# A change to a kernel

A Trainium2 kernel in raw Bass. Each change is traced through the code before it is run; then its result is given, and at the end why.

## The inputs

From the reference program:

~~~python
D_MODEL = 2048
BATCH = 1
SEQ = 256
DEPTH = 2
DEC_BATCH = 8
DEC_SEQ = 8
PAST_LEN = 2048
PAGE_SIZE = 128
N_MIXERS = 2
N_RET_LAYERS = (DEPTH + 1) // 2
N_CONV_LAYERS = DEPTH // 2
N_META = 16
RET_HEADS = 8
RET_DK = D_MODEL // RET_HEADS
RET_DV = 2 * RET_DK
RET_QK = RET_HEADS * RET_DK
RET_V = RET_HEADS * RET_DV
CHUNK = 128
CONV_WIDTH = 3
CONV_E = D_MODEL
ROPE_BASE = 10000.0
LN_EPS = 1e-5
GN_EPS = 1e-6
DEEPNORM_ALPHA = (2.0 * DEPTH) ** 0.25
DEEPNORM_BETA = (8.0 * DEPTH) ** -0.25
kernel_name = "retnet_shortconv_hybrid_step"
_drawn_inputs = setup_inputs
def setup_inputs(seed: int = 0) -> dict:
    key = jax.random.key(seed)
    ks = jax.random.split(key, 13)
    f32 = jnp.float32
    x_prompt = jax.random.normal(ks[0], (BATCH, SEQ, D_MODEL), f32)
    x_sample = jax.random.normal(ks[1], (DEC_BATCH, DEC_SEQ, D_MODEL), f32)
    gam = 1.0 - np.exp2(-5.0 - np.arange(RET_HEADS, dtype=np.float32))
    s_scale = jnp.asarray((1.0 / (1.0 - gam)) ** 0.5, f32)[None, None, :, None, None]
    state_ret = jax.random.normal(ks[2], (N_RET_LAYERS, DEC_BATCH, RET_HEADS, RET_DK, RET_DV), f32) * s_scale
    state_conv = jax.random.normal(ks[3], (N_CONV_LAYERS, DEC_BATCH, CONV_WIDTH - 1, CONV_E), f32)
    meta = jax.random.normal(ks[4], (N_META, D_MODEL), f32)
    w_ret_in = jax.random.normal(ks[5], (N_RET_LAYERS, D_MODEL, 2 * RET_QK + 2 * RET_V), f32) * D_MODEL ** -0.5
    w_ret_out = (jax.random.normal(ks[6], (N_RET_LAYERS, RET_V, D_MODEL), f32)
                 * (2.0 / (RET_V + D_MODEL)) ** 0.5 * DEEPNORM_BETA)
    w_conv_in = jax.random.normal(ks[7], (N_CONV_LAYERS, D_MODEL, 4 * CONV_E), f32) * D_MODEL ** -0.5
    conv_w = jax.random.normal(ks[8], (N_CONV_LAYERS, CONV_WIDTH, CONV_E), f32) * CONV_WIDTH ** -0.5
    w_conv_out = (jax.random.normal(ks[9], (N_CONV_LAYERS, CONV_E, D_MODEL), f32)
                  * (2.0 / (CONV_E + D_MODEL)) ** 0.5 * DEEPNORM_BETA)
    ln_g = 1.0 + 0.02 * jax.random.normal(ks[10], (DEPTH, D_MODEL), f32)
    ln_b = 0.02 * jax.random.normal(ks[11], (DEPTH, D_MODEL), f32)
    return {"x_prompt": x_prompt, "x_sample": x_sample, "state_ret": state_ret, "state_conv": state_conv,
            "meta": meta, "w_ret_in": w_ret_in, "w_ret_out": w_ret_out, "w_conv_in": w_conv_in,
            "conv_w": conv_w, "w_conv_out": w_conv_out, "ln_g": ln_g, "ln_b": ln_b}
def setup_inputs(seed=0):
    import zlib
    import numpy as np
    out = dict(_drawn_inputs(seed))
    spreads = {}
    factors = {}
    for name, (base, spread) in spreads.items():
        noise = np.random.default_rng([zlib.crc32(name.encode()), seed]).standard_normal(out[name].shape)
        drawn = base * np.exp(spread * noise) if base else spread * noise
        out[name] = __import__('jax').numpy.asarray(drawn.astype(out[name].dtype))
    for name, factor in factors.items():
        out[name] = (out[name] * factor).astype(out[name].dtype)
    return out
~~~

## The kernel

This version passes the check below. Parts that the changes do not touch are left out, as marked.

~~~python
import math
from contextlib import ExitStack
import numpy as np
import concourse.bass as bass
from concourse import mybir
F32 = mybir.dt.float32
F32R = mybir.dt.float32r
ALU = mybir.AluOpType
ACT = mybir.ActivationFunctionType
P = 128
D = 2048
KT = D // P
SEQ, META, NB, DSEQ, PAST = 256, 16, 8, 8, 2048
NSAMP = NB * DSEQ
PROMPT = META + SEQ
# ... lines 16 to 18 left out
N = T - CUT
NOUT = N - (WIDTH - 1)
NP_ = PROMPT - CUT
HEADS, DK, DV = 8, 256, 512
DKB, DVB = DK // P, DV // P
# ... lines 24 to 35 left out
CPH = 32
RAW = 4
SPL = 2
NE = KT
CPE = 8
HEAD_CH = HEADS * CPH
# ... lines 42 to 56 stand in the diff
KV_CONV = {(2, 0): 0, (2, 5): 1, (3, 2): 2, (3, 7): 3}
KU_CONV = {(2, 1): 0, (2, 2): 1, (2, 3): 2, (2, 4): 3, (2, 6): 4, (2, 7): 5, (3, 0): 6, (3, 1): 7,
           (3, 3): 8, (3, 4): 9, (3, 5): 10, (3, 6): 11, (4, 0): 12, (4, 1): 13, (4, 2): 14, (4, 3): 15}
PLAIN = 5
KS_AT = {17: (0, 1, 2), 18: (3, 4, 5), 19: (6, 7), 20: (8, 9), 21: (10, 11)}
# ... lines 62 to 64 left out
def due(table, i, first=False, last=False):
    own = [(0, table[i])] if i in table and not last else []
    return own + ([(1, table[i + CPH])] if i + CPH in table and not first else [])
class Count:
    def __init__(self, sem, per=1, credit=0):
        self.sem, self.per, self.credit = sem, per, credit
    def at(self, r, j=1, back=0):
        return r * self.per + (j + self.credit - back * self.per)
def hybrid_step(nc, x_t, w_head, w_conv, w_cout, s_in, tables, trig, consts, lnp, cw, cs_in,
                y_t, s_prompt, s_out, cs_out):
    ctx = ExitStack()
    with ctx:
        def sb(name, shape, dt=F32):
            return ctx.enter_context(nc.sbuf_tensor(name, [P] + shape, dt))
        def count(name, per=1, credit=0):
            return Count(ctx.enter_context(nc.semaphore(name)), per, credit)
        xh, xl = sb("x_hi", [KT, T + 2], F32R), sb("x_lo", [KT, T + 2], F32R)
        acc = sb("residual", [KT, T])
# ... lines 83 to 86 left out
        lnt = sb("ln_params", [2, 2, KT])
        bank_p = [ctx.enter_context(nc.psum_tensor(f"proj{i}", [P, 512], F32)) for i in range(2)]
        bank_q = ctx.enter_context(nc.psum_tensor("qs", [P, 512], F32))
        bank_r = [ctx.enter_context(nc.psum_tensor(f"side{i}", [P, 512], F32)) for i in range(5)]
# ... lines 91 to 97 left out
        def rb(name, shape, dt=F32):
            return ret.enter_context(nc.sbuf_tensor(name, [P] + shape, dt))
# ... lines 100 to 120 left out
        z_hi = qkz[:, 0:DVB * N].rearrange("p (d n) -> p d n", d=DVB)
        z_lo = qkz[:, DVB * N:2 * DVB * N].rearrange("p (d n) -> p d n", d=DVB)
# ... lines 123 to 155 left out
        p_dve = count("proj_read_dve", 20, 2)
# ... lines 157 to 186 left out
        n_x, n_sq = norms("centred", TURN), norms("squared", TURN)
        n_qs, n_qp = norms("square_added", TURN, TURN), norms("square_multiplied")
# ... lines 189 to 199 left out
        def sums_read(n, k):
            return (p_dve.sem, p_dve.at(HEADS - 1, 5 + k)) if n == 0 else (o_read.sem, k + 1)
        def square_used(n, k):
            return (n_qs[n].sem, n_qs[n].at(0, k + 1)) if k < SQS[n] else (n_qp[n].sem, k + 1 - SQS[n])
        def blk(k, n=0):
            c = slice(META if n else CUT, T)
            return acc[:, k, c] if isinstance(k, int) else acc[:, bass.ds(k, 1), c].rearrange("p a n -> p (a n)")
        def cols(ap, n):
            return ap[:, 2 * n:N]
        def conv_done(j, i):
            return j * CPE + (HEAD_CH + SPL + i + 1)
# ... lines 211 to 216 stand in the diff
        def _(sp):
            def load_chunk(base, r, per, i, src):
                sp.wait_ge(w_l.sem, r * per + (base + i + 1))
                sp.dma_start(w_raw[:, i % RAW, :], src).then_inc(w_in[i % RAW].sem, 16)
            for c in range(XC):
                cs = slice(c * KT // XC, (c + 1) * KT // XC)
# ... lines 223 to 237 left out
            def head_loads(h, first):
                for i in range(first, CPH):
# ... lines 240 to 244 left out
                    for n in KS_AT.get(i, ()):
                        stack_rows(n, k_hi, k_lo, 0, k_st, k_ps, ks_in, kp_in)
                    for n in VS_AT.get(i, ()):
# ... lines 248 to 258 left out
            with sp.Fori(0, NE) as j:
                for i in range(CPE):
# ... lines 261 to 271 left out
        def _(pool):
# ... lines 273 to 285 left out
            def store(h, b, back=0):
                pool.wait_ge(s_new.sem, s_new.at(h, 8 * (b // 4) + 4 + b % 4 + 1, back))
                pool.sem_inc(passed.sem, 1)
                pool.dma_start(s_out[b, h - back], sb_[:, b % 4, :, :]).then_inc(sb_out[b % 4].sem, 16)
            def reload(h, b, back=0):
                pool.wait_ge(sb_out[b % 4].sem, sb_out[b % 4].at(h, 16 * (b // 4 + 1), back))
# ... lines 292 to 301 left out
            def add_sum(n, k):
# ... lines 303 to 307 left out
                pool.tensor_tensor(dst, src, blk(k, n), ALU.add).then_inc(n_su[n].sem, 1)
            def add_square(n, slot, made, before):
                pool.wait_ge(n_sq[n].sem, made)
                pool.wait_ge(n_qs[n].sem, before)
                s = cols(ln_qs, n)
                pool.tensor_tensor(s, s, cols(ln_x[:, slot], n), ALU.add).then_inc(n_qs[n].sem, 1)
# ... lines 314 to 367 left out
            with pool.Fori(3, OUT_CH // 4 - 1) as j:
                for i in range(TURN):
                    add_square(1, i, n_sq[1].at(j, i - 5, 1), n_qs[1].at(j, i - 6, 1))
                for e in range(2):
# ... lines 372 to 374 left out
                    pool.tensor_tensor(s, s, blk(2 * j + e, 1), ALU.add).then_inc(n_su[1].sem, 1)
# ... lines 376 to 385 left out
        def _(act):
            def round_chunk(base, r, per, i):
                rounds = per // RAW
                first = base // RAW
                act.wait_ge(w_in[i % RAW].sem, r * (16 * rounds) + 16 * (first + i // RAW + 1))
                act.wait_ge(w_hu.sem, r * per + (base + i + 1))
                act.wait_ge(w_l.sem, r * per + (base + i + 1 - SPL + RAW))
                act.copy(w_hi[:, i % SPL, :], w_raw[:, i % RAW, :]).then_inc(w_h.sem, 1)
# ... lines 394 to 402 left out
            def first_mean():
                act.wait_ge(n_first[1].sem, 1)
                act.activation(cols(ln_c, 1), bank_q[:, 2:N], ACT.Copy, scale=float(KT // FIRST)).then_inc(n_c[1].sem, 1)
# ... lines 406 to 409 left out
            def square(n, slot, made):
                act.wait_ge(n_x[n].sem, made)
                x = cols(ln_x[:, slot], n)
                act.activation(x, x, ACT.Square).then_inc(n_sq[n].sem, 1)
            def head(h, first, last=False):
# ... lines 415 to 421 left out
                def z_round(*js):
                    for j in js:
                        act.wait_ge(z_f.sem, z_f.at(h, j + 1))
                        act.copy(z_hi[:, j, :], tmp[:, j % 2, 0:N]).then_inc(z_h.sem, 1)
                def side(i):
# ... lines 427 to 439 left out
                    if 10 <= i <= 16 and i % 2 == 0:
                        g = 4 + (i - 10) // 2
                        act.wait_ge(w_lu.sem, w_lu.at(h, 2 * g + 2))
                        act.copy(v_t[:, g - 4, :], bank_p[g % 2][:, 0:T]).then_inc(p_act.sem, 1)
# ... lines 444 to 456 left out
                    if i == 17:
                        for m in range(3):
                            rows = KEY[m][1]
                            act.wait_ge(vt_done.sem, vt_done.at(h, m + 1))
                            act.copy(v_hi[0:rows, m, :], bank_r[m][0:rows, :]).then_inc(vn_h.sem, 1)
                    if 18 <= i <= 24 and i % 2 == 0:
                        g = 8 + (i - 18) // 2
                        act.wait_ge(w_lu.sem, w_lu.at(h, 2 * g + 2))
                        act.activation(gate[:, g - 8, :], bank_p[g % 2][:, 0:N], ACT.Silu).then_inc(p_act.sem, 1)
# ... lines 466 to 476 left out
                for i in range(CPH):
                    if i > 1 and i - 1 not in EARLY or i == 1 and not first:
                        round_chunk(0, h, CPH, i)
                    if i in EARLY:
                        round_chunk(0, h, CPH, i + 1)
                    side(i)
                    for t in QS_AT.get(i, ()):
                        s_round(t)
                    if last and i == 25:
                        act.wait_ge(ln_in.sem, 16)
                        act.copy(xh[:, :, T:T + 2], lnt[:, :, 0, :].rearrange("p a k -> p k a")).then_inc(gx_h.sem, 1)
                    if last and i >= 26:
                        gained_hi(i - 26)
                round_chunk(0, h, CPH, CPH)
                if last:
# ... lines 492 to 499 left out
            def norm(first):
                act.activation(gate_touch[:, :], gate_touch[:, :], ACT.Sqrt).then_inc(gate_set.sem, 1)
                for k in range(first, KT):
                    square(1, k % TURN, k + 1)
                act.wait_ge(n_mean[1].sem, 1)
                act.copy(cols(ln_m, 1), bank_r[0][:, 2:N]).then_inc(n_m[1].sem, 1)
# ... lines 506 to 517 left out
            def z_gate(j):
                act.wait_ge(c_n.sem, c_n.at(j, 3))
                act.activation(z_sb[:, :], t_z[:, 0:NOUT], ACT.Silu, bias=gb[:, 2, 1:2]).then_inc(c_z.sem, 1)
            def block_bias(j):
                act.wait_ge(n_s[0].sem, n_s[0].at(j))
# ... lines 523 to 536 stand in the diff
                        act.wait_ge(n_mean[0].sem, 1)
                        act.activation(ln_m[:, :], bank_r[0][:, 0:N], ACT.Copy, scale=-1.0).then_inc(n_m[0].sem, 1)
                        gain_bias(0, 0, bank_p[0], N, 2)
                    if i == 4:
                        act.activation(gate_touch[:, :], gate_touch[:, :], ACT.Sqrt).then_inc(gate_set.sem, 1)
                        gain_bias(0, 1, bank_p[1], N, 3)
                    if i == 6:
                        std(0)
                        act.activation(gate_touch[:, :], gate_touch[:, :], ACT.Silu).then_inc(gate_set.sem, 1)
# ... lines 546 to 560 stand in the diff
                    if i == 3:
                        gain_bias(j, 0, bank_p[0], N, 2)
                    if i == 4:
                        gain_bias(j, 1, bank_p[1], N, 3)
                        c_bias(j)
                    if i == 5:
                        block_bias(j)
                    if i == 6:
# ... lines 569 to 574 stand in the diff
            conv(1, conv_first_end)
            for j in range(2, PLAIN):
                conv(j)
            with act.Fori(PLAIN, NE) as j:
# ... lines 579 to 585 stand in the diff
                        for q in range(TURN):
                            square(1, q, n_x[1].at(j, q - 5, 1))
            for j in range(3):
                out_chunks(j)
            with act.Fori(3, OUT_CH // 4 - 1) as j:
# ... lines 591 to 593 left out
            for k in range(KT):
# ... lines 595 to 597 left out
        def _(dve):
            f = lambda ap: ap.bitcast(F32)
            TT = dve.tensor_tensor
            def rest_chunk(base, r, per, i):
                dve.wait_ge(w_h.sem, r * per + (base + i + 1))
                dve.wait_ge(w_lu.sem, r * per + (base + i + 1))
                TT(w_lo[:, i % SPL, :], w_raw[:, i % RAW, :], f(w_hi[:, i % SPL, :]), ALU.subtract).then_inc(w_l.sem, 1)
            dve.sem_inc(w_l.sem, w_l.credit)
            dve.sem_inc(p_dve.sem, p_dve.credit)
# ... lines 607 to 609 left out
            for c in range(XC):
                cs = slice(c * KT // XC, (c + 1) * KT // XC)
                dve.wait_ge(x_h.sem, c + 1)
                TT(xl[:, cs, 0:T], acc[:, cs, :], f(xh[:, cs, 0:T]), ALU.subtract).then_inc(x_l.sem, 1)
# ... lines 614 to 623 left out
            add = ALU.add
            def kv_update(h, t, back):
                g, r = t // 4, t % 4
                f, d = g // 2, g % 2
                if d == 0:
                    dve.wait_ge(sb_in[r].sem, sb_in[r].at(h, 16 * (f + 1), back))
                dve.wait_ge(kv_done.sem, kv_done.at(h, g + 1, back))
                dve.wait_ge(sd_set.sem, sd_set.at(h, 1, back))
                s = sb_[:, r, d, :]
                dve.scalar_tensor_tensor(s, s, sd_h[:, :], bank_r[1 + r][:, :], ALU.mult, add).then_inc(s_new.sem, 1)
            def centre(k, slot, free):
# ... lines 635 to 637 left out
                TT(cols(ln_x[:, slot], 1), blk(k, 1), cols(ln_c, 1), ALU.subtract).then_inc(n_x[1].sem, 1)
            def centre_blocks(ks):
                for k in ks:
                    dve.wait_ge(*sums_read(1, k))
                    centre(k, k % TURN, square_used(1, k - TURN) if k >= TURN else None)
            def centre_first(ks):
                dve.wait_ge(n_first[0].sem, 1)
                dve.wait_ge(ks_in.sem, ks_in.at(HEADS - 1, ks_in.per))
                dve.wait_ge(vs_in.sem, vs_in.at(HEADS - 1, vs_in.per))
                for k in ks:
                    dve.wait_ge(*sums_read(0, k))
                    if k >= SLOTS:
                        dve.wait_ge(*square_used(0, k - SLOTS))
                    dve.scalar_tensor_tensor(ln_x[:, k % SLOTS], bank_q[:, 0:N], -float(KT // FIRST), blk(k), ALU.mult,
                                             add).then_inc(n_x[0].sem, 1)
# ... lines 653 to 657 left out
            def head(h, first, last=False):
                def q_or_k(i, bank, raw, t_sem, rot_sem, c0):
# ... lines 660 to 662 left out
                    if i == 0:
                        TT(raw[:, 0, :], src, cos, ALU.mult)
                        TT(raw[:, 1, :], src, sin, ALU.mult).then_inc(p_dve.sem, 1)
                    else:
                        TT(tmp[:, 0, 0:n], src, sin, ALU.mult).then_inc(t_sem.sem, 1)
                        TT(tmp[:, 1, 0:n], src, cos, ALU.mult).then_inc(p_dve.sem, 1)
                        dve.wait_ge(t_sem.sem, t_sem.at(h))
                        TT(raw[:, 0, :], raw[:, 0, :], tmp[:, 0, 0:n], ALU.subtract).then_inc(rot_sem.sem, 1)
                        dve.wait_ge(p_dve.sem, p_dve.at(h, 2 if raw is q_raw else 4))
                        TT(raw[:, 1, :], raw[:, 1, :], tmp[:, 1, 0:n], add).then_inc(rot_sem.sem, 1)
                def s_rest(t):
# ... lines 674 to 676 left out
                    TT(s_lo[:, t % 2, :], sa[:, b % 2, t % 2, :], f(s_hi[:, t % 2, :]), ALU.subtract).then_inc(s_l.sem, 1)
                def out_read(c):
                    for e in range(2):
                        if e == 0:
                            dve.wait_ge(o_even.sem, o_even.at(h, c + 1))
# ... lines 682 to 688 stand in the diff
                        q_or_k(0, bank_p[0], q_raw, q_t, q_rot, CUT)
                    if i == 4:
                        dve.wait_ge(w_lu.sem, w_lu.at(h, 4))
                        q_or_k(1, bank_p[1], q_raw, q_t, q_rot, CUT)
# ... lines 693 to 696 left out
                        TT(qs, q_raw[:, :, NP_:N], dec, ALU.mult).then_inc(qs_t.sem, 1)
                        dve.wait_ge(q_h.sem, q_h.at(h))
                        TT(q_lo, q_raw, f(q_hi), ALU.subtract).then_inc(q_l.sem, 1)
                        dve.wait_ge(qz_h.sem, qz_h.at(h))
                        qs4 = qs.rearrange("p d (b r) -> p d b r", b=NB)
                        for d in range(DKB):
                            z = TT(qz_rows[:, d, :, 64:72], qs4[:, d], f(qz_rows[:, d, :, 0:8]), ALU.subtract)
                        z.then_inc(qz_l.sem, 1)
                    if i == 6:
                        dve.wait_ge(w_lu.sem, w_lu.at(h, 6))
                        q_or_k(0, bank_p[0], k_raw, k_t, k_rot, 0)
                    if i == 8:
                        dve.wait_ge(w_lu.sem, w_lu.at(h, 8))
                        q_or_k(1, bank_p[1], k_raw, k_t, k_rot, 0)
                        dve.wait_ge(k_h.sem, k_h.at(h))
                        TT(kt_lo, k_raw, f(kt_hi), ALU.subtract).then_inc(k_l.sem, 1)
                    if i == 9:
                        dve.wait_ge(k_rot.sem, k_rot.at(h, 2))
                        dec = tab[:, KD_AT:KD_AT + T].unsqueeze(1).to_broadcast([P, DKB, T])
                        TT(k_dec, k_raw, dec, ALU.mult).then_inc(k_d.sem, 1)
                    if i == 12:
                        for m in range(3):
                            rows = KEY[m][1]
                            src = (bank_r[3][0:rows, 256 * m:256 * m + 256] if m < 2 else bank_r[4][0:rows, 0:256])
                            dve.wait_ge(kn_h.sem, kn_h.at(h, max(m + 1, 2)))
                            o, hi = k_lo[0:rows, m, :], f(k_hi[0:rows, m, :])
                            TT(o, src, hi, ALU.subtract).then_inc(kn_l.sem, 1)
                    if i in (13, 14):
                        ms = ((0, 1), (2,))[i - 13]
                        for m in ms:
                            rows, n, bank = KEY[m][1], SC[m][1], bank_r[(1, 2, 0)[m]]
# ... lines 728 to 730 left out
                            TT(tmp[0:rows, m % 2, 0:n], bank[0:rows, 0:n], tab[0:rows, M_AT[m]:M_AT[m] + n],
                               ALU.mult).then_inc(a_f.sem, 1)
                        for m in ms:
# ... lines 734 to 736 left out
                            TT(a_lo[0:rows, at], tmp[0:rows, m % 2, 0:n], f(a_hi[0:rows, at]), ALU.subtract).then_inc(a_l.sem, 1)
                    if i == 17:
                        for m in range(3):
                            rows = KEY[m][1]
                            dve.wait_ge(vn_h.sem, vn_h.at(h, m + 1))
                            TT(v_lo[0:rows, m, :], bank_r[m][0:rows, :], f(v_hi[0:rows, m, :]), ALU.subtract).then_inc(vn_l.sem, 1)
                    if i == 19:
# ... lines 744 to 746 left out
                        TT(y_f[:, 1, :], bank_q[:, :], f(y_f[:, 0, :]), ALU.subtract).then_inc(yf_l.sem, 1)
                    if i in (19, 20):
                        for t in ((0, 1), (2,))[i - 19]:
                            rows = QRY[t][1]
                            dve.wait_ge(y_done.sem, y_done.at(h, t + 1))
                            dve.bn_stats(stat[0:rows, t, :], bank_r[t][0:rows, :]).then_inc(y_st.sem, 1)
# ... lines 753 to 755 left out
                    if i == 20:
                        dve.wait_ge(y_ag.sem, y_ag.at(h, 3))
                        dve.tensor_scalar(gvar[:, :], mv[:, :, 1], GN_EPS, None, add).then_inc(y_ve.sem, 1)
                    if i == 21:
                        dve.wait_ge(y_rs.sem, y_rs.at(h))
                        for t in range(3):
                            rows = QRY[t][1]
                            dve.tensor_scalar(y_n[0:rows, t, :], bank_r[t][0:rows, :], mv[0:rows, t, 0:1],
                                              rstd[0:rows, t:t + 1], ALU.subtract, ALU.mult).then_inc(y_nm.sem, 1)
                    if i in (23, 24):
                        for j in range(3) if i == 23 else (3,):
                            dve.wait_ge(yt_done.sem, yt_done.at(h, j + 1))
                            dve.wait_ge(p_act.sem, p_act.at(h, 5 + j))
                            if j >= 2:
                                dve.wait_ge(z_l.sem, z_l.at(h, j - 1))
                            TT(tmp[:, j % 2, 0:N], bank_r[j % 3][:, 0:N], gate[:, j, :], ALU.mult).then_inc(z_f.sem, 1)
                            dve.wait_ge(z_h.sem, z_h.at(h, j + 1))
# ... lines 773 to 780 stand in the diff
                        rest_chunk(0, h, CPH, i)
                    else:
                        if i > 1 or i == 1 and not first:
                            rest_chunk(0, h, CPH, i)
# ... lines 785 to 790 stand in the diff
                        TT(xl[:, :, T:T + 2], lnt[:, :, 0, :].rearrange("p a k -> p k a"), f(xh[:, :, T:T + 2]),
# ... lines 792 to 802 stand in the diff
                head(h, False)
            head(HEADS - 1, False, True)
            def mean_step(n):
                v = [cols(ln_v[:, i], n) for i in range(3)]
                dve.wait_ge(n_m[n].sem, 1)
                if n == 0:
                    dve.scalar_tensor_tensor(v[1], bank_q[:, 0:N], float(KT // FIRST), ln_m[:, :], ALU.mult, add).then_inc(n_f[n].sem, 1)
                else:
                    TT(v[1], cols(ln_m, n), cols(ln_c, n), ALU.subtract).then_inc(n_f[n].sem, 1)
                dve.wait_ge(n_f[n].sem, 1)
                TT(v[0], v[1], v[1], ALU.mult).then_inc(n_f[n].sem, 1)
            def variance(n, bank):
                v = [cols(ln_v[:, i], n) for i in range(3)]
                dve.wait_ge(n_f[n].sem, 2)
                dve.wait_ge(n_qp[n].sem, KT - SQS[n])
                dve.scalar_tensor_tensor(v[0], bank[:, 2 * n:N], LN_EPS, v[0], add, ALU.subtract).then_inc(n_f[n].sem, 1)
# ... lines 819 to 821 left out
            def norm():
# ... lines 823 to 825 left out
                def less(ks):
                    for k in ks:
                        TT(blk(k, 1), blk(k, 1), cols(ln_m, 1), ALU.subtract).then_inc(n_t2[1].sem, 1)
                less(range(LESS, LESS + 2))
                over_std(1)
                less(range(LESS + 2, KT))
                dve.wait_ge(n_f[1].sem, 4)
                for k in range(KT):
                    if k < LESS:
                        dve.wait_ge(n_t[1].sem, k + 1)
                    else:
                        dve.wait_ge(n_t2[1].sem, k - LESS + 1)
                    dve.scalar_tensor_tensor(blk(k, 1), blk(k, 1), lnt[:, 0, 1, k:k + 1], cols(ln_r, 1), ALU.mult,
                                             ALU.mult).then_inc(n_s[1].sem, 1)
            def read_proj(j, q, bank, out, n):
                dve.wait_ge(c_g.sem, c_g.at(j, q + 1))
                dve.scalar_tensor_tensor(out, ln_m[:, N - n:N], gb[:, q, 0:1], bank[:, 0:n], ALU.mult, add).then_inc(c_t.sem, 1)
            def scale_proj(j, q, out, n):
                dve.wait_ge(c_t.sem, c_t.at(j, q + 1))
                TT(out, out, ln_r[:, N - n:N], ALU.mult).then_inc(c_n.sem, 1)
            def weights(j, n):
                return cwt[:, j, n:n + 1] if isinstance(j, int) else w_j[:, n:n + 1]
            def block_params(j):
                at = bass.ds(j, 1)
                if not isinstance(j, int):
# ... lines 851 to 853 left out
            def gated_input(j):
# ... lines 855 to 858 left out
                dve.scalar_tensor_tensor(u[:, 0:NP_], t_v[:, 0:NP_], b, c_sb[:, 0:NP_], add, ALU.mult).then_inc(c_v.sem, 1)
                dve.scalar_tensor_tensor(u_s[:, :, 2:], bs(t_v[:, NP_:N]), b, bs(c_sb[:, NP_:N]), add, ALU.mult).then_inc(c_v.sem, 1)
            def taps(j, ns):
                dve.wait_ge(c_v.sem, c_v.at(j, 2))
                dve.wait_ge(c_st.sem, c_st.at(j))
                if not isinstance(j, int):
                    dve.wait_ge(c_w.sem, c_w.at(j) - PLAIN)
                for n in ns:
                    w0 = weights(j, n)
                    for s, (dst, src) in enumerate(((cv[:, 0:SEQ], u[:, n:n + SEQ]), (cv_s, u_s[:, :, n:n + DSEQ]))):
                        if n == 0:
                            dve.tensor_scalar(dst, src, w0, None, ALU.mult).then_inc(c_x.sem, 1)
                        else:
                            dve.wait_ge(c_x.sem, c_x.at(j, 2 * (n - 1) + s + 1))
                            dve.scalar_tensor_tensor(dst, src, w0, dst, ALU.mult, add).then_inc(c_x.sem, 1)
# ... lines 874 to 877 left out
            def block_norm(j, step):
                if step == 0:
                    TT(blk(j), blk(j), ln_m[:, :], add).then_inc(n_t2[0].sem, 1)
# ... lines 881 to 883 left out
            def gated_output(j):
                dve.wait_ge(c_n.sem, c_n.at(j, 4))
                dve.wait_ge(c_z.sem, c_z.at(j))
                dve.scalar_tensor_tensor(b_z[:, :], t_b[:, 0:NOUT], gb[:, 3, 1:2], z_sb[:, :], add, ALU.mult).then_inc(c_b.sem, 1)
                dve.wait_ge(c_b.sem, c_b.at(j))
                dve.wait_ge(c_x.sem, c_x.at(j, 6))
                TT(m_f[:, :], b_z[:, :], cv[:, :], ALU.mult).then_inc(c_m.sem, 1)
            def conv_first():
                for i in range(CPE):
                    if i:
# ... lines 894 to 900 stand in the diff
                        variance(0, bank_r[3])
                        over_std(0)
                rest_chunk(HEAD_CH, 0, CPE, CPE)
                dve.wait_ge(n_f[0].sem, 4)
                read_proj(0, 0, bank_p[0], c_sb[:, :], N)
                read_proj(0, 1, bank_p[1], t_v, N)
# ... lines 907 to 910 left out
            def conv_first_end(i):
# ... lines 912 to 915 left out
                if i == 1:
                    read_proj(0, 2, bank_r[1], t_z[:, 0:NOUT], NOUT)
                    read_proj(0, 3, bank_r[2], t_b[:, 0:NOUT], NOUT)
# ... lines 919 to 926 left out
            def conv(j, before=None):
                for i in range(CPE):
                    if i:
                        rest_chunk(HEAD_CH, j, CPE, i)
                    if before:
                        before(i)
                    if isinstance(j, int) and (j, i) in KU_CONV:
                        kv_update(HEADS, KU_CONV[j, i], 1)
                    if i == (2 if before else 0):
                        block_params(j)
                    if i == (4 if before else 1):
                        block_norm(j, 0)
                    if i == (5 if before else 2):
                        if not isinstance(j, int):
# ... lines 941 to 961 left out
            def conv_rest(j):
# ... lines 963 to 965 left out
                TT(sq(m_lo[:, at, :]), m_f[:, :], f(sq(m_hi[:, at, :])), ALU.subtract).then_inc(c_ml.sem, 1)
# ... lines 967 to 972 left out
            dve.wait_ge(n_o[0].sem, KT)
            def block_read(j, e):
                dve.wait_ge(w_lu.sem, out_done(j, 2 * e + 1))
                a = blk(2 * j + e, 1)
                dve.scalar_tensor_tensor(a, a, ALPHA, bank_p[e][:, 0:NOUT], ALU.mult, add).then_inc(o_read.sem, 1)
# ... lines 978 to 988 left out
            with dve.Fori(3, OUT_CH // 4 - 2) as j:
                out_chunks(j)
                dve.wait_ge(o_read.sem, o_read.at(j, 2))
                for i in range(TURN):
                    centre(TURN * j + (i - 6), i, (n_qs[1].sem, n_qs[1].at(j, i - 8)))
# ... lines 994 to 998 left out
        def _(pe):
            mm = pe.matmul
# ... lines 1001 to 1007 left out
            def proj(base, r, per, i, bank, n, rhs_h, rhs_l, first, last, by_block=None):
                wh, wl = w(w_hi, i % SPL), w(w_lo, i % SPL)
# ... lines 1010 to 1023 left out
            def kv_multiply(h, g, back):
                f, d = g // 2, g % 2
                if g:
                    pe.wait_ge(s_new.sem, s_new.at(h, 4 * g, back))
                else:
                    pe.wait_ge(ks_in.sem, ks_in.at(h, ks_in.per, back))
                    pe.wait_ge(vs_in.sem, vs_in.at(h, vs_in.per, back))
# ... lines 1031 to 1034 left out
            def first_mean(n):
                pe.wait_ge(n_su[n].sem, FIRST)
                mm(bank_q[:, 2 * n:N], ones, cols(ln_s4, n), start=True, stop=True).then_inc(n_first[n].sem, 1)
            def head(h, first, last=False):
# ... lines 1039 to 1046 left out
                def side(i):
# ... lines 1048 to 1088 left out
                    if i in (22, 23):
# ... lines 1090 to 1099 left out
                        mm(bank_q[:, :], k_ps[:, c], v_ps[:, :], start=False, stop=True).then_inc(st_done.sem, 1)
                    for t in QS_AT.get(i, ()):
# ... lines 1102 to 1107 left out
                        mm(bank_q[:, :], qb, s_hi[:, t % 2, :], start=(t == 0), stop=False)
                        x = mm(bank_q[:, :], qb, s_lo[:, t % 2, :], start=False, stop=(t == 15))
                        x.then_inc(s_q.sem, 1)
                    if i == 19:
                        rows = QRY[2][1]
                        o = bank_r[2][0:rows, :]
                        pe.wait_ge(yf_l.sem, yf_l.at(h))
                        mm(o, fold[:, :], y_f[:, 0, :], start=True, stop=False)
                        mm(o, fold[:, :], y_f[:, 1, :], start=False, stop=False)
# ... lines 1117 to 1122 left out
                    for back, t in due(KV_AT, i, first, last):
                        kv_multiply(h, t, back)
                    if i == 22:
                        y_turn(0, 1, 2)
                def out(i):
                    c = i - 24
                    wh = w_hi[:, i % SPL, :].rearrange("p (k n) -> p k n", k=DVB)
# ... lines 1130 to 1150 stand in the diff
                    if c == 0:
                        hi_rows(1)
                        lo_rows(0)
                    else:
# ... lines 1155 to 1157 left out
                for i in range(24):
                    g, kept = i // 2, i < 4 or i >= 16
                    if i % 2 == 0:
                        if g < 2:
                            pe.wait_ge(p_dve.sem, p_dve.at(h, g - 1))
                        elif g < 6:
                            pe.wait_ge(p_dve.sem, p_dve.at(h, g - 1))
# ... lines 1165 to 1167 left out
                    def ready(k):
                        pe.wait_ge(x_l.sem, (k0 + k) * XC // KT + 1)
                    proj(0, h, CPH, i, bank_p[g % 2], T - c0, lambda k: xh[:, k0 + k, c0:T],
                         lambda k: xl[:, k0 + k, c0:T], i % 2 == 0, i % 2 == 1, ready if first and i < 2 else None)
                    side(i)
                for i in range(24, CPH):
                    out(i)
                    side(i)
                    if last and i == 28:
# ... lines 1177 to 1181 left out
            def norm_parts(n, sq):
                mean = bank_r[0][:, 2 * n:N]
                def squares(ks):
                    for k in ks:
                        pe.wait_ge(n_sq[n].sem, k + 1)
                        mm(sq, ones, cols(ln_x[:, k % (TURN if n else SLOTS)], n), start=False,
                           stop=(k == KT - 1)).then_inc(n_qp[n].sem, 1)
                def means(ks):
                    for k in ks:
                        pe.wait_ge(*sums_read(n, k))
                        x = mm(mean, ones, blk(k, n), start=False, stop=(k == KT - 1))
                    return x
                def start_squares():
                    pe.wait_ge(n_qs[n].sem, n_qs[n].at(0, SQS[n]))
                    mm(sq, ones, cols(ln_qs, n), start=True, stop=False)
                def start_means():
                    pe.wait_ge(n_su[n].sem, SUMS)
                    mm(mean, ones, cols(ln_su, n), start=True, stop=False)
                return squares, means, start_squares, start_means
            def norm(early):
                squares, means, start_squares, start_means = norm_parts(1, bank_q[:, 2:N])
                if early:
                    start_squares()
                    start_means()
                    means(range(SUMS, KT - 1))
                else:
                    squares(range(SUMS, KT - 1))
                    means((KT - 1,)).then_inc(n_mean[1].sem, 1)
                    squares((KT - 1,))
            def conv(j, at, first, after_first=False):
                def group(i):
                    return (0, 1, 0, 1, 0, 0, 1, 1)[i], 8 * (0, 0, 1, 1, 0, 1, 0, 1)[i]
                squares, means, start_squares, start_means = norm_parts(0, bank_r[3][:, 0:N])
                for i in range(CPE):
                    bank, k0 = group(i)
                    bank, c0 = bank_r[1 + bank] if first and i >= 4 else bank_p[bank], (CUT if i < 4 else META)
                    if first and i == 0:
                        pe.wait_ge(gx_l.sem, 1)
                        pe.wait_ge(p_dve.sem, p_dve.at(HEADS - 1, 19))
                    if first and i == 1:
                        pe.wait_ge(p_dve.sem, p_dve.at(HEADS - 1, 20))
                    if not first:
# ... lines 1224 to 1233 left out
                    proj(HEAD_CH, at, CPE, i, bank, T + 2 - c0, lambda k: xh[:, k0 + k, c0:T + 2],
                         lambda k: xl[:, k0 + k, c0:T + 2], i in (0, 1, 4, 6), i in (2, 3, 5, 7),
                         ready if first and i in (0, 2) else None)
                    if isinstance(j, int) and (j, i) in KV_CONV:
                        kv_multiply(HEADS, KV_CONV[j, i], 1)
# ... lines 1239 to 1247 stand in the diff
                conv(j, j, False)
            with pe.Fori(PLAIN, NE) as j:
                conv(j, j, False)
            def out_conv(j, first=False):
                for i in range(4):
                    g, k0 = i // 2, 8 * (i % 2)
                    if i == 2 and first:
                        pe.wait_ge(c_t.sem, c_t.at(NE - 1, 4))
                    if i % 2 == 0 and not first:
# ... lines 1257 to 1259 left out
                    proj(HEAD_CH + CONV_CH, j, 4, i, bank_p[g % 2], NOUT, lambda k: m_hi[:, k0 + k, :],
                         lambda k: m_lo[:, k0 + k, :], i % 2 == 0, i % 2 == 1, ready if first and i < 2 else None)
                    if i == 0 and isinstance(j, int) and j == 2:
                        first_mean(1)
                    if i == 2 and isinstance(j, int) and j == OUT_CH // 4 - 1:
# ... lines 1265 to 1273 left out
def head_tables():
# ... lines 1275 to 1283 left out
    for h in range(HEADS):
# ... lines 1285 to 1291 left out
        last = np.where(samp < 0, PROMPT - 1, DSEQ - 1)
# ... lines 1293 to 1349 left out
~~~

## The check

Each version is built for the chip and then run in the instruction-level simulator with its race detector on. The run must end, and the outputs must be finite and agree with the reference within bounds. A version can fail by a data race, a semaphore race, a deadlock, NaN or inf, wrong values, a read of memory that it has not written, or a refusal by the build. The simulator fills memory that was never written with NaN and refuses most reads of bytes that still belong to an earlier tile.

## Change 1, to the kernel above

~~~diff
--- before.py
+++ after.py
@@ -42,15 +42,14 @@
 CONV_CH = NE * CPE
 OUT_CH = KT * 2
 ROWS_U = 10
-FIRST, SUMS, SQS, TURN, LESS = 4, KT - 2, (KT - 2, KT - 2), 3, 13
+FIRST, SUMS, SQS, TURN, LESS = 4, KT - 2, (KT - 3, KT - 2), 3, 13
 SLOTS = 8
-CENTRE_AT = {30: (0,), 31: (1,)}
-CENTRE_CONV = {1: (2, 3, 4), 2: (5, 6, 7, 8), 3: (9, 10, 11, 12), 4: (13, 14, 15)}
+CENTRE_CONV = {0: (0, 1), 1: (2, 3, 4), 2: (5, 6, 7, 8), 3: (9, 10, 11, 12), 4: (13, 14, 15)}
 CONV_W = WIDTH + 2
 QS_AT = {5: (0,), 6: (1,), 7: (2,), 10: (3, 4), 11: (5,), 12: (6, 7), 13: (8,), 14: (9, 10), 15: (11,),
          16: (12, 13), 17: (14,), 18: (15,)}
-KV_AT = {25: 0, 29: 1, 33: 2, 37: 3}
-KU_AT = {26 + t: t for t in range(16)}
+KV_AT = {25: 0, 29: 1, 33: 2, 38: 3}
+KU_AT = {26 + t + t // 8: t for t in range(16)}
 EARLY = (4, 9)
 XC = 8
 KV_NEXT = 2
@@ -211,6 +210,8 @@
         def out_done(j, i):
             return j * 4 + (HEAD_CH + CONV_CH + SPL + i + 1)
         block = ctx.enter_context(nc.Block())
+        def out_bank(c, e):
+            return bank_r[0] if c == 1 and e == 0 else bank_p[e]
         def w(src, slot):
             return src[:, slot, :].rearrange("p (k n) -> p k n", k=8)
         @block.sync
@@ -523,14 +524,12 @@
                 b = cwt[:, j, WIDTH + 1:CONV_W] if isinstance(j, int) else w_j[:, WIDTH + 1:CONV_W]
                 act.activation(blk(j), blk(j), ACT.Identity, bias=b).then_inc(n_o[0].sem, 1)
             def conv_first():
-                for q in CENTRE_AT:
-                    for k in CENTRE_AT[q]:
-                        square(0, k, k + 1)
-                for i in range(CPE):
-                    if i:
-                        round_chunk(HEAD_CH, 0, CPE, i)
+                for i in range(1, CPE):
+                    round_chunk(HEAD_CH, 0, CPE, i)
                     if i == 1:
                         gained_hi(7)
+                        for k in CENTRE_CONV[0]:
+                            square(0, k, k + 1)
                     for k in CENTRE_CONV.get(i, ()):
                         square(0, k % SLOTS, k + 1)
                     if i == 3:
@@ -546,15 +545,15 @@
                         gain_bias(0, 2, bank_r[1], NOUT, 5)
                 round_chunk(HEAD_CH, 0, CPE, CPE)
                 c_bias(0)
+                round_chunk(HEAD_CH, 0, CPE, CPE + 1)
             def conv_first_end():
                 gain_bias(0, 3, bank_r[2], NOUT, 7)
                 z_gate(0)
             def conv(j, before=None):
-                for i in range(CPE):
-                    if i:
-                        round_chunk(HEAD_CH, j, CPE, i)
-                    if i == 1 and before:
-                        before()
+                if before:
+                    before()
+                for i in range(2, CPE):
+                    round_chunk(HEAD_CH, j, CPE, i)
                     if i == 2 and before:
                         conv_hi(0)
                         block_bias(0)
@@ -569,6 +568,7 @@
                         gain_bias(j, 2, bank_p[0], NOUT, 5)
                         z_gate(j)
                 round_chunk(HEAD_CH, j, CPE, CPE)
+                round_chunk(HEAD_CH, j, CPE, CPE + 1)
                 gain_bias(j, 3, bank_p[1], NOUT, 7)
                 conv_hi(j)
             conv_first()
@@ -579,7 +579,8 @@
                 conv(j)
             def out_chunks(j):
                 for i in range(1, 4 if isinstance(j, int) and j == OUT_CH // 4 - 1 else 5):
-                    round_chunk(HEAD_CH + CONV_CH, j, 4, i)
+                    if i > 1 or not isinstance(j, int) or j > 0:
+                        round_chunk(HEAD_CH + CONV_CH, j, 4, i)
                     if i == 2 and isinstance(j, int) and j == 2:
                         first_mean()
                     if i == 1 and not isinstance(j, int):
@@ -682,7 +683,7 @@
                         else:
                             dve.wait_ge(w_lu.sem, w_lu.at(h, 24 + c + 1))
                         a = acc[:, 2 * c + e, CUT:T]
-                        TT(a, a, bank_p[e][:, 0:N], add).then_inc(p_dve.sem, 1)
+                        TT(a, a, out_bank(c, e)[:, 0:N], add).then_inc(p_dve.sem, 1)
                 def side(i):
                     if i == 2:
                         dve.wait_ge(w_lu.sem, w_lu.at(h, 2))
@@ -773,8 +774,6 @@
                             TT(z_lo[:, j, :], tmp[:, j % 2, 0:N], f(z_hi[:, j, :]), ALU.subtract).then_inc(z_l.sem, 1)
                     if i >= 25:
                         out_read(i - 25)
-                    for back, t in due(KU_AT, i, first, last):
-                        kv_update(h, t, back)
                 for i in range(CPH):
                     if i == 24:
                         side(i)
@@ -785,6 +784,8 @@
                         side(i)
                     for t in QS_AT.get(i, ()):
                         s_rest(t)
+                    for back, t in due(KU_AT, i, first, last):
+                        kv_update(h, t, back)
                     if last and i == 25:
                         dve.wait_ge(ln_in.sem, 16)
                         dve.wait_ge(gx_h.sem, 1)
@@ -792,11 +793,10 @@
                            ALU.subtract).then_inc(gx_l.sem, 1)
                     if last and i >= 26:
                         gained_lo(i - 26)
-                    if last and i in CENTRE_AT:
-                        centre_first(CENTRE_AT[i])
                 rest_chunk(0, h, CPH, CPH)
                 out_read(7)
                 if last:
+                    centre_first(CENTRE_CONV[0])
                     gained_lo(6)
             head(0, True)
             with dve.Fori(1, HEADS - 1) as h:
@@ -894,7 +894,8 @@
                         rest_chunk(HEAD_CH, 0, CPE, i)
                     if i == 1:
                         gained_lo(7)
-                    centre_first(CENTRE_CONV.get(i, ()))
+                    if i:
+                        centre_first(CENTRE_CONV.get(i, ()))
                     if i == 5:
                         mean_step(0)
                     if i == 6:
@@ -1130,21 +1131,22 @@
                     wl = w_lo[:, i % SPL, :].rearrange("p (k n) -> p k n", k=DVB)
                     def hi_rows(e):
                         g = 12 + 2 * c + e
+                        o = out_bank(c, e)[:, 0:N]
                         if g < 14:
                             pe.wait_ge(p_act.sem, p_act.at(h, g - 5))
-                        else:
+                        elif c != 1 or e != 0:
                             pe.wait_ge(p_dve.sem, p_dve.at(h, g - 9))
                         for k in range(DVB):
                             if c == 0 and e == 0:
                                 pe.wait_ge(z_l.sem, z_l.at(h, k + 1))
-                            x = mm(bank_p[e][:, 0:N], wh[:, k, P * e:P * e + P], z_hi[:, k, :], start=(k == 0), stop=False)
-                            x = mm(bank_p[e][:, 0:N], wh[:, k, P * e:P * e + P], z_lo[:, k, :], start=False, stop=False)
+                            x = mm(o, wh[:, k, P * e:P * e + P], z_hi[:, k, :], start=(k == 0), stop=False)
+                            x = mm(o, wh[:, k, P * e:P * e + P], z_lo[:, k, :], start=False, stop=False)
                         if e == 1:
                             x.then_inc(w_hu.sem, 1)
                     def lo_rows(e):
                         pe.wait_ge(w_l.sem, w_l.at(h, i + 1))
                         for k in range(DVB):
-                            x = mm(bank_p[e][:, 0:N], wl[:, k, P * e:P * e + P], z_hi[:, k, :], start=False, stop=(k == DVB - 1))
+                            x = mm(out_bank(c, e)[:, 0:N], wl[:, k, P * e:P * e + P], z_hi[:, k, :], start=False, stop=(k == DVB - 1))
                         x.then_inc((o_even if e == 0 else w_lu).sem, 1)
                     pe.wait_ge(w_h.sem, w_h.at(h, i + 1))
                     hi_rows(0)
@@ -1239,9 +1241,9 @@
                     if first and i == 1:
                         start_means()
                         means(range(SUMS, KT)).then_inc(n_mean[0].sem, 1)
-                    if first and i == 4:
+                    if first and i == 5:
                         start_squares()
-                        squares(range(SUMS, KT))
+                        squares(range(SQS[0], KT))
             conv(0, 0, True)
             conv(1, 1, False, True)
             for j in range(2, PLAIN):
~~~

### Trace

1. The diff in order.
- Constants: `SQS[0]` goes 14→13, `CENTRE_AT` goes away, and `CENTRE_CONV` gains `0: (0, 1)`. `KV_AT` for g=3 goes 37→38. `KU_AT` becomes 26..33 for t=0..7 and 35..42 for t=8..15.
- `out_bank(c, e)` puts the c=1, e=0 output block in `bank_r[0]`.
- ACT `conv_first`: squares 0 and 1 move after `gained_hi(7)`, and chunk `CPE + 1` is rounded at the end.
- ACT `conv`: rounds now run 2..9, with 9 ahead of `gain_bias(j, 3, ...)` and `conv_hi(j)`. `out_chunks(0)` skips its round 1.
- DVE: `out_read` uses `out_bank`, `kv_update` moves after `s_rest`, and `centre_first((0, 1))` moves after `out_read(7)`. `conv_first` skips index 0.
- PE: `out` uses `out_bank` and drops one `p_dve` wait. Squares move from i=4 to i=5 and start at `SQS[0]`.

2. Squares. PE's `start_squares` waits `n_qs[0].at(0, 13)`, then multiplies k=13,14,15, three increments of `n_qp[0]`. `variance` waits `KT - SQS[n]` = 3, which agrees. `square_used(0, k)` is asked only for k=0..7, all below 13. Pool's adds for n=0 are left out, so their use of `SQS` is not visible.

3. Can moving the squares to i=5 make a cycle? PE needs squares 14..16, made by ACT at i=4 from DVE's i=4 centres. DVE's `variance` sits at i=6, after rest 6, which needs PE chunk 4 and ACT round 6. ACT's `std(0)` comes after round 6. PE chunk 5 needs only round 5 and rest 5, both earlier. `bank_r[3]` has no other user there: conv 0 uses `bank_r[1]` and `bank_r[2]` from i=4, and the first late `kv_multiply` is at (2, 0). This has no cycle.

4. Centres. DVE issues 0,1 after `out_read(7)`, then 2,3,4 at i=1, so `n_x[0]` keeps its order. The `if i:` guard stops 0,1 from being issued twice. ACT starts at i=1 and squares 0,1 explicitly, then 2,3,4: `made` is 1,2,3,4,5. `centre_first` needs `n_first[0]`, whose issue point on PE is left out; `first_mean` itself needs only `n_su` ≥ 4. It also needs `ks_in`, `vs_in` and `p_dve` 5 and 6, already posted by `out_read(0)`. `bank_q` is next rewritten by the n=1 first mean, in out_conv j=2.

5. Chunk 9 round. Its waits are `w_hu` ≥ base+10 (hi use of chunk 7) and `w_l` ≥ base+12. The latter's credit follows from `load_chunk`, which reuses a slot of RAW=4 at base+i+1, so the credit is 4 and the wait means rest 7 is done. Could either depend on `gain_bias(j, 3)` or `conv_hi(j)`, now later on ACT? `gain_bias(j, 3)` reads the product of PE chunk 7, which itself needs rest 7, so nothing before rest 7 on DVE can wait for it. No cycle follows.

6. Count check at the last conv, j=15: the `w_in` wait is 15·32 + 16·(64+2+1) = 1552. Out chunk 1 would wait 16·(96+0+1) = 1552. It is the same chunk, rounded once, because `if i > 1 or not isinstance(j, int) or j > 0` skips it in `out_chunks(0)`. Conv 0 rounds 1..9, conv 1 rounds 10..17 in running count, and each later conv eight more, so none is lost or doubled.

7. Did round 9 after `conv_hi(j)` protect `bank_p[1]` from PE's next chunk 1? That bank is read by `gain_bias(j, 3)` and by `read_proj`, which waits `c_g` and then posts `c_t`. A PE wait on `c_t` would cover both; `out_conv` shows one, `c_t.at(NE - 1, 4)`. The wait for conv is in left-out lines 1224–1233, so nothing printed shows a fault. For `bank_p[0]` in the first out chunk, round 8 still follows `gain_bias(j, 2)` and `z_gate(j)`, whose `c_n` 3 implies `c_t` 3.

8. `out_bank`. At c=1, e=0 PE writes `bank_r[0]` with no wait of its own. The previous reader is DVE's j=3 gate product at i=24, `bank_r[j % 3]`. PE's c=0 hi rows wait `z_l.at(h, k + 1)` up to 4; `z_lo` j=3 is issued after a wait on `z_h` 4, which needs `z_f` 4, the increment of that very read. So the read has completed before out(25).

9. The other users: DVE reads the block after `o_even` c+1=2. For c=1, e=1, g=15, so PE waits `p_dve` 6, block 1 read, which frees `bank_p[1]`. For c=2, e=0, g=16, PE waits 7, block 2 read from `bank_r[0]`, and block 0 (count 5) was read before, so `bank_p[0]` is free. PE's next use of `bank_r[0]` is the next head's scores, or `start_means` in conv 0; both follow the count-7 wait. `kv_multiply` results are read from `bank_r[1..4]` only. `start=(k == 0)` opens the group and `stop=(k == DVB - 1)` ends it.

10. State updates. g=1 at 29 needs 4 updates, t=3 at i=29. g=2 at i=1 needs t=7, DVE i=1. t=8 at i=3 needs kv 3, PE i=1. g=3 at i=6 needs t=11, DVE i=6, after `w_lu.at(h, 6)`, chunks 0..5. t=12 at i=7 needs kv 4, PE i=6, whose chunk 6 needs rest 6 only. t=15 lands at i=10. All sixteen indices are visited once, and `due` leaves the last head's own to `KU_CONV`.

11. Does t=15, now behind `s_rest(3)` and `s_rest(4)`, race or lock with the key transposes into `bank_r[3]` and `bank_r[4]`? DVE reads those at i=12. t=14 (`bank_r[3]`) now follows `k_dec` on DVE, so `k_d` alone would not cover it. In the old order t=15 already followed `k_dec`, which suggests but does not prove that a wait on `s_new` must exist for that bank; if it does, its place and count are in left-out lines 1048–1088. For a cycle, `s_rest(4)` needs ACT's i=10 rounds, which need PE chunk 9 and slot releases t=1,2 from PE i=6,7. A PE wait in side(10) can be met. Pool's order of stores against loads is also left out.

12. Weighing: no printed line shows a failure, and the counts agree. The riskiest new access is PE's write to `bank_r[0]` at c=1, closed by `pe.wait_ge(z_l.sem, z_l.at(h, k + 1))`. What remains are the unseen PE waits around t=14 and around conv chunk 1, where a data race would be the likely form. The forecast is a pass.

Verdict before the run: it passes the check (chance of passing: 77 in 100).

### Result

The version passed the check. It also gave the right result on a Trainium2 chip.

## Why change 1 passed

A near version deadlocked:

~~~text
DeadlockException: Deadlock detected!
simulate(): machine quiescent with 46 timeline(s) still parked — deadlock:
  core 0 I-13225: parked on SemWait { wait: SyncWait { sync_type: semaphore, id: 123, ant_name: Some("w_hi_made"), wait_mode: sem_ge_imm, wait_value: Some(264), wait_reg: None }, receive_overhead_ns: 29 }
  core 0 I-13
~~~

From that version to this one:

~~~diff
--- before.py
+++ after.py
@@ -1244,5 +1244,5 @@
                     if first and i == 5:
                         start_squares()
-                        squares(range(SUMS, KT))
+                        squares(range(SQS[0], KT))
             conv(0, 0, True)
             conv(1, 1, False, True)
~~~

The easiest place to break is the count of `n_qp[0]`. The change sets `SQS[0]` to `KT - 3` = 13 but leaves `SUMS` at 14. DVE's `variance` waits `dve.wait_ge(n_qp[n].sem, KT - SQS[n])`, now 3. PE posts one increment per multiply in `squares`, so `squares(range(SQS[0], KT))` gives k=13, 14, 15: three increments.

The near version kept `range(SUMS, KT)`, k=14 and 15, and posts only two. DVE would stay in `variance(0, bank_r[3])` at i=6, before rest 7, and ACT would then likely stay in `std(0)`, before round 7; the body of `std` is left out, so its wait on the variance is inferred. Conv 0's chunk 7 needs `w_h` at 256+7+1 = 264, the parked value on `w_hi_made`. That semaphore is likely `w_h`, and the parked instruction is likely PE's read of chunk 7; the message does not name the engine, and both the semaphore's declaration and PE's wait are left out. The rule comes from the code: the increments posted must reach the count waited for. The same line also adds the square of block 13, which a sum ending after thirteen squares would lack.

For `out_bank`, `z_l` up to 4 orders DVE's read of `bank_r[0]` before PE's write.

The trace in hindsight. The forecast was right. Step 2 decided it: thirteen pooled squares plus k=13, 14, 15, and a wait of 3. It closed in advance the exact fault of the near version. Step 3 rightly found no cycle in the move to i=5. Step 11 rests on a guess: "a wait on `s_new` must exist" is inferred from the old order, and the lines are left out. Step 7 leaves PE's `bank_p[1]` wait unseen, and steps 2 and 11 leave Pool's adds and stores unseen. The pass shows no race or deadlock there in the simulator and the chip result was right, but neither shows which unseen wait does the work.

To carry over. When a constant that splits a sum between two engines changes, recount every loop that posts and every wait that counts: here `range(SQS[0], KT)` must give `KT - SQS[0]` increments, even where `SUMS` used to have the same value.
